# A change to a kernel

A Trainium2 kernel in raw Bass. Each change is traced through the code before it is run; then its result is given, and at the end why.

## The inputs

From the reference program:

~~~python
D_MODEL = 1024
BATCH = 1
SEQ = 1024
DEPTH = 1
DEC_BATCH = 8
DEC_SEQ = 4
PAST_LEN = 8192
PAGE_SIZE = 128
DN_HEADS = 8
DN_HEAD_DIM = 64
DN_WIDTH = DN_HEADS * DN_HEAD_DIM
QKV_DIM = 3 * DN_WIDTH
CONV_W = 4
DN_CHUNK = 64
S5_GROUP_CH = 16
S5_WIDTH = D_MODEL // 2
S5_GROUPS = S5_WIDTH // S5_GROUP_CH
S5_STATE = 64
IN_COLS = QKV_DIM + DN_WIDTH + 2 * DN_HEADS + S5_WIDTH + 2 * D_MODEL
MOE_GROUPS = 4
EXPERTS_PER_GROUP = 8
N_EXPERTS = MOE_GROUPS * EXPERTS_PER_GROUP
TOP_K = 2
EXPERT_FF = 256
RMS_EPS = 1e-6
L2_EPS = 1e-6
kernel_name = 'hybrid_gdn_s5_hmoe_step'
~~~

The reference program's inputs, by name, type and shape:

~~~text
x_prompt: float32 [1, 1024, 1024]
x_sample: float32 [8, 4, 1024]
state_conv: float32 [1, 8, 3, 1536]
state_delta: float32 [1, 8, 8, 64, 64]
state_ssm_re: float32 [1, 8, 32, 64]
state_ssm_im: float32 [1, 8, 32, 64]
norm_mix_w: float32 [1, 1024]
w_in: float32 [1, 1024, 4624]
conv_w: float32 [1, 4, 1536]
a_log: float32 [1, 8]
dt_bias: float32 [1, 8]
head_norm_w: float32 [1, 64]
w_a_up: float32 [1, 512, 1024]
s5_lambda_re: float32 [1, 32, 64]
s5_lambda_im: float32 [1, 32, 64]
s5_log_step: float32 [1, 32]
s5_b_re: float32 [1, 32, 64, 16]
s5_b_im: float32 [1, 32, 64, 16]
s5_c_re: float32 [1, 32, 16, 64]
s5_c_im: float32 [1, 32, 16, 64]
s5_d: float32 [1, 512]
w_glu: float32 [1, 512, 512]
w_b_up: float32 [1, 512, 1024]
w_o: float32 [1, 1024, 1024]
norm_ffn_w: float32 [1, 1024]
w_router_coarse: float32 [1, 1024, 4]
w_router_fine: float32 [1, 1024, 32]
w_expert_up: float32 [1, 32, 1024, 512]
w_expert_down: float32 [1, 32, 256, 1024]
norm_final_w: float32 [1024]
~~~

## The kernel

This version passes the check below. Parts that the changes do not touch are left out, as marked.

~~~python
from contextlib import ExitStack
import concourse.bass as bass
from concourse import mybir
F32 = mybir.dt.float32
I32 = mybir.dt.int32
ALU = mybir.AluOpType
ACT = mybir.ActivationFunctionType
AX = mybir.AxisListType.X
D = 1024
SEQ = 1024
NB, TS = 8, 4
NS = NB * TS
NT = SEQ + NS
KD = D // 128
TT_ = (NT + 127) // 128
# ... lines 16 to 26 left out
L = 8
K5 = SEQ // L
KS = K5 + NB
NG, EG = 4, 8
E = NG * EG
FF = 256
EPS = 1e-6
NTILE = (2 * NT + E * 127) // 128
# ... lines 35 to 45 left out
        self.eng, self.sem, self.n = eng, sem, 0
# ... lines 47 to 50 left out
def hybrid_step(nc, x_p, x_s, st_conv, st_delta, st_re, st_im, norm_mix, w_in, conv_w, a_log, dt_bias, head_norm,
# ... lines 52 to 55 left out
    with ctx:
        def sb(name, shape, dt=F32):
            return ctx.enter_context(nc.sbuf_tensor(name, shape, dt))
        def dram(name, shape, dt=F32):
            return nc.dram_tensor(name, shape, dt, kind="Internal").ap()
        def sem(name):
            return ctx.enter_context(nc.semaphore(name))
# ... lines 63 to 69 left out
        na_d = dram("na_d", (HP, 2, NC_, HC, HC))
        gc_d = dram("gc_d", (H, SEQ))
        beta_d = dram("beta_d", (H, SEQ))
        gs_d = dram("gs_d", (2, TS, NB, H))
# ... lines 74 to 81 stand in the diff
        head_ones = sb("head_ones", [128, 128])
        head_sel = sb("head_sel", [H, HP, 128])
# ... lines 84 to 90 left out
        def at(off, *dims):
            n = 1
            for d in dims:
                n *= d
            v = arena[:, off:off + n]
            if len(dims) == 2:
                return v.rearrange("p (a b) -> p a b", a=dims[0])
            if len(dims) == 3:
                return v.rearrange("p (a b c) -> p a b c", a=dims[0], b=dims[1])
            return v
# ... lines 101 to 126 left out
        X = [at(r, GA, KS), at(r + GA * KS, GA, KS)]
# ... lines 128 to 201 left out
        x1 = at(q, TT_, D)
# ... lines 203 to 212 left out
        xg = [at(q2 + i * D, D) for i in range(2)]
        xgT = [at(q2 + 2048 + i * D, KD, 128) for i in range(2)]
        yo = [at(q2 + 4096 + i * D, D) for i in range(2)]
# ... lines 216 to 218 left out
        assert q2 + 7680 <= q - 4096
        JF = at(q - 4096, D)
# ... lines 221 to 231 stand in the diff
        WB = at(q, D)
        q += D
        off = [q]
        def small(*dims):
            n = 1
            for d in dims:
                n *= d
# ... lines 239 to 247 stand in the diff
        zero = sb("zero", [128, 128])
        te_i = sb("te_i", [1, NTILE + 1], I32)
        NOV = NTILE - E
        SKIP = 8192.0
        pos, y_pos = small(2, TT_), small(TT_)
# ... lines 253 to 259 stand in the diff
        gcP = sb("gcP", [128, 2, C])
        dlB = sb("dlB", [128, HP, NC_])
# ... lines 262 to 264 left out
        st = sb("st", [128, 8])
        P = ctx.enter_context(nc.psum_tensor("P", [128, 8, 512], F32))
# ... lines 267 to 272 left out
        s_job = sem("s_job")
        s_jev = sem("s_jev")
        s_6 = sem("s_6")
        s_6f = sem("s_6f")
# ... lines 277 to 337 left out
        s_z = [sem("s_z0"), sem("s_z1")]
# ... lines 339 to 346 left out
        s_gt = [sem("s_gt0"), sem("s_gt1")]
        s_ya = sem("s_ya")
        s_yf = sem("s_yf")
        s_mix = sem("s_mix")
        s_wo = sem("s_wo")
        s_xr = [sem("s_xr0"), sem("s_xr1")]
        s_x = [sem(f"s_xt{i}") for i in range(3)] + s_z + s_gt + s_xr
# ... lines 354 to 358 left out
        s_h2d = [sem("s_h2d0"), sem("s_h2d1")]
        s_h2s = [s_ygd, s_U]
        H2S = [16 * L * 4, 16 * L]
        s_io = sem("s_io")
        s_ex = sem("s_ex")
        s_exa = sem("s_exa")
        s_M = sem("s_M")
        s_pos = sem("s_pos")
        s_zid = sem("s_zid")
        s_sct = sem("s_sct")
        s_idn = sem("s_idn")
        s_idx = sem("s_idx")
        s_te = sem("s_te")
        s_yz = sem("s_yz")
        s_wd = [sem(f"s_wd{i}") for i in range(NWE)]
        s_xg = [sem("s_xg0"), sem("s_xg1")]
# ... lines 375 to 377 left out
        s_dn = sem("s_dn")
        s_yoa = sem("s_yoa")
# ... lines 380 to 395 stand in the diff
        s_qsd = [sem("s_qsd0"), sem("s_qsd1")]
        s_inv = sem("s_inv")
# ... lines 398 to 411 left out
        JOBS = [("u", j) for j in range(4)] + [("z", j) for j in range(4)] + [("g", j) for j in range(8)]
        N_JOBS_S5 = len(JOBS)
        J_W, J_Y = 5, 12
        AB = len(JOBS)
# ... lines 416 to 419 left out
        N_JOBS = len(JOBS)
# ... lines 421 to 427 left out
        def post1(m):
            return JOBS[m] if AB < m < N_JOBS_QKV else None
        def f_tile(m):
            kind, hp = JOBS[m]
# ... lines 432 to 442 stand in the diff
        def KZ_COUNT(m):
            return sum(kind != "q" for kind, _ in JOBS[AB + 1:m + 1])
        n7_scan = N7_X + N7_Y + 1 + 12 + sum({"q": 1 + 1, "k": 1 + 2 + 2 + 1, "v": 1 + 2 + 1}[k] for k, _ in
                                       JOBS[AB + 1:N_JOBS_QKV]) + 2 * HP
        def N7_R(i):
            return n7_scan + NC_ + 2 * HP + i + 1
        def expert_tiles(eng, run):
            run(0, E)
            eng.wait_ge(s_te, 1)
            count = eng.value_load(te_i[0:1, NTILE:NTILE + 1], min_val=0, max_val=NTILE)
# ... lines 453 to 459 stand in the diff
        @block.gpsimd
        def _(pool):
# ... lines 462 to 479 left out
            pool.sem_inc(s_yz, 1)
            for b in range(2):
                link(pool.memset(stage[b].rearrange("p (s k) -> p s k", s=L)[:, 0:L - TS, K5:KS], 0.0))
            pl = Count(pool, s_pool)
# ... lines 484 to 486 left out
            pool.sem_inc(s_HB, 1)
# ... lines 488 to 490 left out
            pool.sem_inc(s_kzz, 1)
# ... lines 492 to 505 left out
            for hp in TB_ORDER:
# ... lines 507 to 511 left out
                pool.sem_inc(s_tbz, 1)
# ... lines 513 to 515 left out
            pool.sem_inc(s_tbz, 1)
            pool.wait_ge(s_jev, N_JOBS)
# ... lines 518 to 520 left out
            pool.sem_inc(s_rings, 1)
            for c in range(NC_):
                for ring, src, q, used in ((KB, KN, 1, s_wT), (VB, VN, 0, s_vu), (KDr, KN, 2, s_ou)):
                    if c >= 2:
                        pool.wait_ge(used, c - 1)
                    for b in range(2):
                        h = slice(64 * b, 64 * b + 64)
                        ins = pool.tensor_tensor(ring[c % 2][h, :, h], src[h, :, c, :],
                                                 N1[h, q, :, c].unsqueeze(2).broadcast_to([64, HP, 64]), ALU.mult)
                        if b == 0:
                            pl(ins)
                    ins.then_inc(s_kb, 1)
                    pool.wait_ge(s_kb, 3 * c + 1 + (KB, VB, KDr).index(ring))
# ... lines 534 to 542 stand in the diff
                pool.wait_ge(s_pos, i + 1)
# ... lines 544 to 586 stand in the diff
            def bank6():
                if n6[0]:
                    pe.wait_ge(s_6f, n6[0])
                n6[0] += 1
                return P[:, 6, :]
# ... lines 592 to 596 left out
            def job(n, between=None):
# ... lines 598 to 605 left out
                for k in range(KD):
# ... lines 607 to 609 left out
                    if l:
                        m.then_inc(s_job, 1)
# ... lines 612 to 615 left out
            pe.transpose(bank6()[:, 0:65], PARN[0:65, :], ident[0:65, 0:65]).then_inc(s_6, 1)
            def first_job(j, k0):
# ... lines 618 to 622 left out
                if (j, k0) == (NBK - 1, 4):
                    m.then_inc(s_job, 1)
            for i in range(TT_):
# ... lines 626 to 628 left out
                pe.wait_ge(s_6f, max(i, 1))
# ... lines 630 to 825 left out
            def first(q):
# ... lines 827 to 942 left out
            def places(i):
# ... lines 944 to 950 left out
                m.then_inc(s_6, 1)
# ... lines 952 to 972 left out
            def gathered(i):
                pe.wait_ge(s_xg[i % 2], 16 * (i // 2 + 1))
# ... lines 975 to 979 left out
            def down(i):
                pe.wait_ge(s_hat, i + 1)
                pe.wait_ge(s_wd[i % NWE], 16 * (i // NWE + 1))
                if i >= 2:
                    pe.wait_ge(s_yoa, i - 1)
                    pe.wait_ge(s_yov, i - 1)
                b = 2 + 2 * (i % 2)
                for o in range(2):
                    for k in range(2):
# ... lines 989 to 998 stand in the diff
                    pe.wait_ge(s_xgT6, i + 1)
                    pe.wait_ge(s_xgT7, i + 1)
                    if i >= 2:
                        pe.wait_ge(s_ha, i - 1)
                    for k in range(KD):
                        m = pe.matmul(P[:, i % 2, :], xgT[i % 2][:, k, :], WU[i % NWE][:, k, :], start=k == 0,
                                      stop=k == KD - 1)
# ... lines 1006 to 1011 stand in the diff
                    bank = bank6()
                    for k in range(2):
                        m = pe.transpose(bank[:, 128 * k:128 * k + 128], hact[i % 2][:, 128 * k:128 * k + 128], ident)
                    m.then_inc(s_6, 1)
                down(hi - 1)
# ... lines 1017 to 1034 stand in the diff
            n6 = [0]
            def bank6():
                n6[0] += 1
                dve.wait_ge(s_6, n6[0])
                return P[:, 6, :]
            def read6(ins):
                ins.then_inc(s_6f, 1)
                dve.wait_ge(s_6f, n6[0])
            for d in range(2):
                link(dve.memset(CTp[d], 0.0))
            dve.sem_inc(s_ctz, 1)
            read6(dve.tensor_copy(par[:], bank6()[:, 0:65]))
            def h_tile(i):
# ... lines 1048 to 1050 left out
                dve.wait_ge(s_6, 2 + i)
                dve.tensor_tensor(hT[:, :, 128 * i:128 * i + n], v,
                                  par[:, W_MIX:W_MIX + KD].unsqueeze(2).broadcast_to([128, KD, n]),
                                  ALU.mult).then_inc(s_6f, 1)
                dve.wait_ge(s_6f, 2 + i)
# ... lines 1056 to 1102 left out
            bk = bank6()
# ... lines 1104 to 1113 left out
            small = (sq[:, 2, :], sq[:, 3, :])
# ... lines 1115 to 1208 left out
            def y_evict(a):
                if a % 2 == 0:
                    bk = bank6()
                else:
                    dve.wait_ge(s_7, N7_X + a // 2 + 1)
                    bk = P[:, 7, :]
                for b in range(2):
                    g = 2 * a + b
                    ins = dve.scalar_tensor_tensor(Y5[:, g, :], U[:, g, :], Dt[:, g:g + 1], bk[:, b * KS:(b + 1) * KS],
# ... lines 1218 to 1280 left out
            for n in QSTEPS:
# ... lines 1282 to 1284 left out
                if post1(m):
# ... lines 1286 to 1289 left out
                    for i in range(1, 4):
# ... lines 1291 to 1293 left out
                        ins = dve.scalar_tensor_tensor(sa, sr[:, :, i:i + TS], wcol, sa, ALU.mult, ALU.add)
# ... lines 1295 to 1313 left out
                if post1(m):
                    kind, hp = JOBS[m]
                    if kind != "q":
                        for q in (0, 2):
                            bk = bank6().rearrange("p (c f) -> p c f", c=4)
# ... lines 1319 to 1335 left out
            bk = bank6().rearrange("p (q a b c) -> p q a b c", q=4, a=HP, b=2)
# ... lines 1337 to 1399 left out
            for c in range(NC_):
                dve.wait_ge(s_vu, c + 1)
                dve.tensor_copy(vn[c % 2].rearrange("p a b -> p (a b)"), P[:, c % 2, :]).then_inc(s_vn, 1)
                link(dve.tensor_tensor(Sd, S2[c % 2], dlB[:, :, c].unsqueeze(2).broadcast_to([128, HP, 128]), ALU.mult))
                bk = bank6()
# ... lines 1405 to 1407 left out
                dve.sem_inc(s_6f, 1)
# ... lines 1409 to 1411 left out
                if n == 6 * TS - 1:
                    dve.sem_inc(s_so, 1)
# ... lines 1414 to 1418 left out
            dve.sem_inc(s_os, 1)
# ... lines 1420 to 1436 left out
            dve.sem_inc(s_mix, 1)
            link(dve.memset(lg, 0.0))
            link(dve.memset(lf, 0.0))
            def router(i):
                n = rows(i)
                read6(dve.tensor_copy(h2T[i % 2][:, 0:4, 0:n], bank6().rearrange("p (k t) -> p k t", k=4)[:, :, 0:n]))
                bk = bank6()
                link(dve.tensor_copy(lg[0:n, i, :], bk[0:n, 0:NG]))
# ... lines 1445 to 1450 stand in the diff
            link(dve.memset(Pfx[:, 0, :], 0.0))
            def first_largest(o, v, top, scratch, highest, n):
                link(dve.scalar_tensor_tensor(scratch, v, top, desf[:, 0:n], ALU.is_equal, ALU.mult))
                link(dve.tensor_reduce(highest, scratch, AX, ALU.max))
# ... lines 1455 to 1477 left out
            def places(i):
                bk = bank6()
                link(dve.tensor_scalar(sc32[:, 0, :], bk[:, 0:E], 128.0, SKIP, ALU.is_ge, ALU.mult))
                ins = dve.tensor_tensor(slot[:, i, :], bk[:, 0:E], e_slot, ALU.add)
                if i < TT_ - 1:
                    read6(ins)
                else:
                    link(ins)
                    read6(dve.tensor_copy(cnt, bk[:, E:2 * E]))
                link(dve.tensor_tensor(slot[:, i, :], slot[:, i, :], sc32[:, 0, :], ALU.add))
                for j in range(2):
                    link(dve.tensor_tensor(sc32[:, j, :], slot[:, i, :], g(E12[j])[:, i, :], ALU.mult))
# ... lines 1490 to 1495 stand in the diff
                b = 2 * (i % 3)
                a = 4 * (i % 2)
                if i >= 2:
                    places(i - 2)
# ... lines 1500 to 1505 stand in the diff
                                  xr[i % 2][0:n, :].rearrange("p (a b) -> p a b", a=2), ALU.add).then_inc(s_x1, 1)
                dve.wait_ge(s_sq3, 2 * (i + 1))
                link(dve.reciprocal(st[0:n, a + 3:a + 4], st[0:n, a + 2:a + 3]))
                if i == 0:
                    dve.wait_ge(s_wb, 48)
                if i >= 2:
                    dve.wait_ge(s_h2d[i % 2], 32 * (i // 2))
                    dve.wait_ge(s_h2s[i % 2], H2S[i % 2] + 16 * (i // 2))
# ... lines 1514 to 1534 stand in the diff
                link(dve.tensor_scalar(tiles, tiles, 1.0, 0.0, ALU.subtract, ALU.max))
                link(dve.tensor_tensor_scan(incl, ones[:, 0:E], tiles, 0.0, ALU.mult, ALU.add))
                link(dve.tensor_tensor(before, incl, tiles, ALU.subtract))
# ... lines 1538 to 1561 left out
            def gathered(i):
                bk = bank6()
                if i >= 2:
                    dve.wait_ge(s_up, i - 1)
                dve.tensor_copy(xgT[i % 2][:, 0:4].rearrange("p a b -> p (a b)"), bk).then_inc(s_xgT6, 1)
                dve.wait_ge(s_xgT6, i + 1)
                dve.sem_inc(s_6f, 1)
            def down(i):
# ... lines 1570 to 1580 stand in the diff
                        gathered(i + 1)
# ... lines 1582 to 1588 stand in the diff
                        owners(1)
                        tile_table()
                    if i in (3, 4):
# ... lines 1592 to 1603 stand in the diff
                    dve.tensor_copy(hactT[i % 2].rearrange("p a b -> p (a b)"), bk[:, 0:2 * 128]).then_inc(s_hat, 1)
                    dve.wait_ge(s_hat, i + 1)
                    dve.sem_inc(s_6f, 1)
# ... lines 1607 to 1636 stand in the diff
            n7 = [0]
# ... lines 1638 to 1651 left out
            def send(sems, *copies):
                b = nstg[0] % 2
                for dst, src in copies:
                    act.dma_start(dst, src).then_inc(sems[b], 16)
# ... lines 1656 to 1661 left out
            def evacuate(n, func):
                act.wait_ge(s_job, n + 1)
                o = stage_free()
                b = NBK * (n % 2)
                act.activation(blocks3(o[:, 0:NT]), P[:, b:b + NBK, 0:TBK], func).then_inc(s_jev, 1)
# ... lines 1667 to 1675 left out
            for i in range(TT_):
                n = rows(i)
                a = 4 * (i % 2)
                act.wait_ge(s_x[i], 16)
                if i >= 2:
                    act.wait_ge(s_xs, i - 1)
                act.activation(xsq[0:n, :], xt[i][0:n, :], ACT.Square, accum_out=st[0:n, a:a + 1]).then_inc(s_xsq, 1)
# ... lines 1683 to 1706 left out
            bk = bank7()
# ... lines 1708 to 1712 left out
            bk = bank7().rearrange("p (q a c) -> p q a c", q=4, a=8)
# ... lines 1714 to 1716 left out
            for q in range(4):
                for b in range(2):
                    h = slice(64 * b, 64 * b + 64)
                    ins = act.activation(CTp[q % 2][h, 8 * (q // 2):8 * (q // 2) + 8, b, :], bk[h, q], ACT.Copy,
                                         scale=(1.0, -1.0)[q % 2])
# ... lines 1722 to 1761 left out
            bk = bank7()
# ... lines 1763 to 1799 left out
            for n in QSTEPS:
                m = n - 1
                if post1(m):
# ... lines 1803 to 1819 left out
                    act.activation(acc[:, SEQ:NT].rearrange("p (n t) -> p n t", n=NB), sr[:, :, 0:TS], ACT.Copy,
                                   scale=wcol).then_inc(s_raw, 1)
# ... lines 1822 to 1843 left out
                def natural(m, q):
                    kind, hp = JOBS[m]
                    bk = bank7().rearrange("p (c f) -> p c f", c=4)
# ... lines 1847 to 1852 left out
                if post1(m):
                    bk = bank7()
# ... lines 1855 to 1885 left out
                if post1(m):
                    bk = bank7()
# ... lines 1888 to 1913 left out
            def w_chunk(c):
                act.activation(wT[c % 2].rearrange("p a b -> p (a b)"), bank7(), ACT.Copy, scale=-1.0).then_inc(s_wT, 1)
                act.wait_ge(s_wT, c + 1)
                act.sem_inc(s_7f, 1)
            def blocks(q):
                act.wait_ge(s_db, q + 1)
                act.activation(Td[q % 2].rearrange("p (a c) i -> p a (c i)", a=2), P[:, 2 * (q % 2):2 * (q % 2) + 2, :],
                               ACT.Copy).then_inc(s_dr, 1)
# ... lines 1922 to 1927 left out
            def squares(t):
                for hp in range(HP):
                    act.activation(SQ2[t][:, hp, :], QT[:, hp, TBK * t:TBK * t + TBK], ACT.Square).then_inc(s_sq2, 1)
            def roots(t):
                for hp in range(HP):
                    act.activation(SQ2[t][:, hp, :], SQ2[t][:, hp, :], ACT.Exp, scale=-0.5).then_inc(s_rn2, 1)
            act.wait_ge(s_rings, 1)
            w_chunk(0)
            for c in range(NC_):
# ... lines 1937 to 1939 left out
                act.activation(QT[:, :, 64 * c:64 * c + 64], P[:, 2 + c % 2, 0:256].rearrange("p (a b) -> p a b", a=HP),
                               ACT.Copy).then_inc(s_oc, 1)
# ... lines 1942 to 1955 left out
            for t in (1, 2):
                for hp in range(HP):
                    read7(act.activation(SQ2[t][:, hp, :], bank7()[:, 0:TBK], ACT.Ln, scale=1.0 / DH, bias=cst[:, 0:1]))
                roots(t)
            def h2_tile(i):
# ... lines 1961 to 1966 stand in the diff
                if i >= 1:
# ... lines 1968 to 1971 left out
                act.activation(junk[0:n, :], x1[0:n, i, :], ACT.Square, accum_out=st[0:n, a:a + 1]).then_inc(s_sq3, 1)
# ... lines 1973 to 1983 stand in the diff
                    act.wait_ge(s_up, i - 1)
                act.activation(xgT[i % 2][:, 4:8].rearrange("p a b -> p (a b)"), bk, ACT.Copy).then_inc(s_xgT7, 1)
                act.wait_ge(s_xgT7, i + 1)
                act.sem_inc(s_7f, 1)
            def down(i):
# ... lines 1989 to 2000 stand in the diff
                        act.wait_ge(s_ha, i - 1)
                    act.activation(gact[i % 2], P[:, i % 2, 0:FF], ACT.Silu).then_inc(s_ga, 1)
                    if i + 1 < hi:
                        gathered(i + 1)
# ... lines 2005 to 2025 stand in the diff
        def _(sp):
            def weights(n):
                if n >= NWR:
                    sp.wait_ge(s_job, n - NWR + 1)
# ... lines 2030 to 2036 left out
            for i in range(TT_):
                src = x_p[0, 128 * i:128 * i + 128, :] if i < 8 else x_s.rearrange("b t d -> (b t) d")
                sp.dma_start(xt[i][0:rows(i), :], src).then_inc(s_x[i], 16)
# ... lines 2040 to 2063 left out
            def cleared(rows_, count):
                sp.wait_ge(s_yz, 1)
                sp.dma_start(rows_.rearrange("(p t) d -> p (t d)", p=128).rearrange("p (a b) -> p a b", b=128),
                             zero[:].unsqueeze(1).broadcast_to([128, count * D // 128 // 128, 128])).then_inc(s_yz, 16)
            for n in range(8, J_Y + 3):
                weights(n)
                if 9 <= n < 9 + X_PARTS:
                    part = E * 128 // X_PARTS
# ... lines 2072 to 2088 left out
            for n in range(N_JOBS_S5, N_JOBS_QKV):
                weights(n)
# ... lines 2091 to 2100 stand in the diff
                    sp.dma_start(beta_d, G0[32:32 + H, 0:SEQ]).then_inc(s_gcd, 16)
                    for q, rows_ in enumerate((G1[0:H], G0[32:32 + H])):
                        for t in range(TS):
                            sp.dma_start(gs_d[q, t].rearrange("n h -> h n"), rows_[:, SEQ + t:NT:TS],
# ... lines 2105 to 2195 left out
            sp.wait_ge(s_mix, 1)
            for i in range(TT_):
# ... lines 2198 to 2200 left out
                sp.dma_start(xr[i % 2][0:rows(i), :], src).then_inc(s_xr[i % 2], 16)
                if i == 1:
                    sp.dma_start(WB, norm_ffn.broadcast_to([128, D])).then_inc(s_wb, 16)
                    sp.dma_start(WRr[:, :, 0:NG], w_rc[0].rearrange("(k p) n -> p k n", p=128)).then_inc(s_wb, 16)
                    sp.dma_start(WRr[:, :, NG:NG + E], w_rf[0].rearrange("(k p) n -> p k n", p=128)).then_inc(s_wb, 16)
# ... lines 2206 to 2219 stand in the diff
                e = i if i < E else sp.value_load(te_i[0:1, i:i + 1], min_val=0, max_val=E - 1)
                expert_up(e, b)
# ... lines 2222 to 2225 left out
            for b in range(2):
                sp.wait_ge(s_xg[b], 16)
# ... lines 2228 to 2243 stand in the diff
                sp.wait_ge(sm, sent[sm])
_INS = ['x_prompt', 'x_sample', 'state_conv', 'state_delta', 'state_ssm_re', 'state_ssm_im', 'norm_mix_w', 'w_in',
# ... lines 2246 to 2265 left out
~~~

## The check

Each version is built for the chip and then run in the instruction-level simulator with its race detector on. The run must end, and the outputs must be finite and agree with the reference within bounds. A version can fail by a data race, a semaphore race, a deadlock, NaN or inf, wrong values, a read of memory that it has not written, or a refusal by the build. The simulator fills memory that was never written with NaN and refuses most reads of bytes that still belong to an earlier tile.

## Change 1, to the kernel above

~~~diff
--- before.py
+++ after.py
@@ -74,8 +74,8 @@
         qs_d = dram("qs_d", (3, TS, NB, DN))
         h2_d = dram("h2_d", (NT, D))
         x_d = dram("x_d", (E * 128, D))
-        idx_d = dram("idx_d", (NTILE * 128, 1))
-        y_d = dram("y_d", (NTILE * 128, D))
+        idx_d = dram("idx_d", (NTILE * 128, 2))
+        acc_d = dram("acc_d", (NT, D))
         os_d = dram("os_d", (TS, NB, DN))
         shift_id = sb("shift_id", [128, 128 + (L - 1) * GC])
         ident = shift_id[:, 0:128]
@@ -221,11 +221,9 @@
         q += 9216
         h2T = [at(q + i * D, KD, 128) for i in range(2)]
         WRr = at(q + 2048, KD, 36)
-        yg = [at(i * D, D) for i in range(2 * TT_)]
         xr = [at(q + 2336 + i * D, D) for i in range(2)]
         h2 = [at(q + 4384 + i * D, D) for i in range(2)]
         yout = [at(q + 4384 + i * D, D) for i in range(4)]
-        DG = h2T[0]
         junk = yout[2]
         WF = at(q + 8480, D)
         q += 9504
@@ -239,9 +237,9 @@
             off[0] += n
             return at(off[0] - n, *dims)
         lg, lf = small(TT_, NG), small(TT_, NG, EG)
-        m4, p4, ohg, sc4 = small(TT_), small(TT_), small(TT_, NG), small(TT_, NG)
+        m4, p4, ohg, sc4, ex5 = small(TT_), small(TT_), small(TT_, NG), small(TT_, NG), small(TT_, NG + 1)
         fs, fm, oh8, sc8 = small(TT_, EG), small(TT_, EG), [small(TT_, EG) for _ in range(2)], small(TT_, EG)
-        m8, w12, e2 = [small(TT_) for _ in range(2)], [small(TT_) for _ in range(2)], small(TT_)
+        m8, tokw, e2 = [small(TT_) for _ in range(2)], small(TT_, 2, 2), small(TT_)
         E12 = [small(TT_, NG, EG) for _ in range(2)]
         Mt, Pfx, slot, sc32 = small(TT_, E), small(TT_, E), small(TT_, E), small(TT_, E)
         tot, tiles, incl, before, cnt, e_slot = [small(E) for _ in range(6)]
@@ -253,7 +251,8 @@
         pos_i, ypos_i, idx_i, tok_i, des_i = [small(n).bitcast(I32) for n in (2 * TT_, 2 * TT_, NTILE, TT_, NTILE)]
         pos_i = pos_i.rearrange("p (a b) -> p a b", a=2)
         ypos_i = ypos_i.rearrange("p (a b) -> p a b", a=2)
-        tokf, desf, tilef, idx_n, o_te = small(TT_), small(EG), small(NTILE), small(128)[0:NTILE], small(NOV)
+        tokf, desf, tilef, idx_n, o_te = small(TT_), small(EG), small(NTILE), small(128, 2)[0:NTILE], small(NOV)
+        wc = small(NTILE)
         assert off[0] <= ARENA, off[0]
         PX = sb("PX", [128, 4, 2, C])
         N1 = sb("N1", [128, 4, HP, NC_])
@@ -380,16 +379,15 @@
         s_yov = sem("s_yov")
         s_yod = [sem("s_yod0"), sem("s_yod1")]
         s_yg = [sem(f"s_yg{i}") for i in range(3)]
-        s_acc = sem("s_acc")
+        s_mw = sem("s_mw")
         s_sqf = sem("s_sqf")
         s_yout = sem("s_yout")
         s_yst = [sem("s_yst0"), sem("s_yst1")]
         s_wf = sem("s_wf")
         s_out4 = s_yst + [s_wo, s_wf]
         STORED = (0, 0, 16, 16)
-        GDEPTH = 5
-        s_yg5 = s_yg + s_h2d
-        GATHERED = [0, 0, 0] + [32 * ((TT_ + 1 - b) // 2) for b in range(2)]
+        s_land = s_yg + s_x[0:3] + s_gt + [s_z[1]]
+        LANDED = [0, 0, 0, 16, 16, 16, 16, 16, 32]
         s_hat = sem("s_hat")
         s_xgT6 = sem("s_xgT6")
         s_xgT7 = sem("s_xgT7")
@@ -432,11 +430,6 @@
             return {"q": 0, "k": HP, "v": 2 * HP}[kind] + hp
         def rows(i):
             return min(128, NT - 128 * i)
-        ORDER = [TT_ - 1] + list(range(TT_ - 1))
-        def summed_by_pe(p):
-            return p % 2 == 1
-        def bank_sum(p):
-            return P[:, 2 * (p // 2):2 * (p // 2) + 2, :]
         w_view = w_in[0].rearrange("(k p) n -> p k n", p=128)
         def QK_COUNT(m):
             return sum(kind != "v" for kind, _ in JOBS[AB + 1:m + 1])
@@ -453,7 +446,7 @@
             for lo in range(E, NTILE, TGROUP):
                 with eng.If(count > lo):
                     run(lo, lo + TGROUP)
-        X_PARTS, Z_PARTS = 4, 8
+        X_PARTS = 4
         EARLY = NWE
         sent = {}
         block = ctx.enter_context(nc.Block())
@@ -534,9 +527,16 @@
             pool.wait_ge(s_mix, 1)
             pl(pool.iota(tok_i[:], pattern=[[128, TT_]], base=0, channel_multiplier=1))
             pl(pool.iota(des_i[:], pattern=[[1, NTILE]], base=0, channel_multiplier=0))
-            pl(pool.memset(idx_n[:], 0.0))
+            pl(pool.memset(idx_n[:], SKIP))
             pool.sem_inc(s_io, 1)
-            pool.wait_ge(s_yz, 1 + 16 * (X_PARTS + Z_PARTS))
+            pool.wait_ge(s_yz, 1 + 16 * X_PARTS)
+            def owner_rows(i, table, limit):
+                n = rows(i)
+                for j in range(2):
+                    pool.indirect_dma_start(idx_d, bass.IndirectOffsetOnAxis(table[0:n, j, i:i + 1], 0),
+                                            tokw[0:n, i, j, :], None, bounds_check=limit - 1, oob_is_err=False
+                                            ).then_inc(s_sct, 16)
+            pool.wait_ge(s_zid, 16)
             for i in range(TT_):
                 n = rows(i)
                 pool.wait_ge(s_h2, i + 1)
@@ -544,43 +544,47 @@
                 for j in range(2):
                     pool.indirect_dma_start(x_d, bass.IndirectOffsetOnAxis(pos_i[0:n, j, i:i + 1], 0), h2[i % 2][0:n, :],
                                             None, bounds_check=E * 128 - 1, oob_is_err=False).then_inc(s_h2d[i % 2], 16)
+                if i >= 1:
+                    pool.wait_ge(s_mw, i)
+                    owner_rows(i - 1, pos_i, E * 128)
             for b in range(2):
                 pool.wait_ge(s_h2d[b], 32 * ((TT_ + 1 - b) // 2))
-            def further_rows():
-                pool.wait_ge(s_zid, 16)
-                for b in range(2):
-                    pool.wait_ge(s_h2s[b], H2S[b] + 16 * ((TT_ + 1 - b) // 2))
-                for i in range(TT_):
-                    n = rows(i)
-                    for j in range(2):
-                        pool.indirect_dma_start(idx_d, bass.IndirectOffsetOnAxis(ypos_i[0:n, j, i:i + 1], 0),
-                                                tokf[0:n, i:i + 1], None).then_inc(s_sct, 16)
-                pool.wait_ge(s_idx, 1)
+            def tile_rows(i):
+                if i >= 2:
+                    pool.wait_ge(s_xgT7, i - 1)
+                    pool.wait_ge(s_xgT6, i - 1)
+                if i < E:
+                    pool.dma_start(xg[i % 2], x_d[128 * i:128 * i + 128, :]).then_inc(s_xg[i % 2], 16)
+                else:
+                    pool.indirect_dma_start(xg[i % 2], None, h2_d, bass.IndirectOffsetOnAxis(idx_i[:, i:i + 1], 0),
+                                            bounds_check=NT - 1, oob_is_err=False).then_inc(s_xg[i % 2], 16)
+            def add_rows(i):
+                pool.wait_ge(s_yoa, i + 1)
+                pool.wait_ge(s_yov, i + 1)
+                if i >= 1:
+                    pool.wait_ge(s_yod[(i - 1) % 2], 16 * ((i - 1) // 2 + 1))
+                pool.indirect_dma_start(acc_d, bass.IndirectOffsetOnAxis(idx_i[:, i:i + 1], 0), yo[i % 2], None,
+                                        bounds_check=NT - 1, oob_is_err=False, compute_op=ALU.add
+                                        ).then_inc(s_yod[i % 2], 16)
             def run(lo, hi):
                 if lo == E:
-                    further_rows()
+                    for b in range(2):
+                        pool.wait_ge(s_h2s[b], H2S[b] + 16 * ((TT_ + 1 - b) // 2))
+                    for i in range(TT_):
+                        owner_rows(i, ypos_i, NTILE * 128)
+                    pool.wait_ge(s_idx, 2)
                 for i in range(lo, hi):
-                    if i >= 2:
-                        pool.wait_ge(s_xgT7, i - 1)
-                        pool.wait_ge(s_xgT6, i - 1)
-                    if i < E:
-                        pool.dma_start(xg[i % 2], x_d[128 * i:128 * i + 128, :]).then_inc(s_xg[i % 2], 16)
-                    else:
-                        pool.indirect_dma_start(xg[i % 2], None, h2_d, bass.IndirectOffsetOnAxis(idx_i[:, i:i + 1], 0)
-                                                ).then_inc(s_xg[i % 2], 16)
-                for b in range(2):
-                    pool.wait_ge(s_yod[b], 16 * hi // 2)
+                    tile_rows(i)
+                    if i == 1:
+                        pool.wait_ge(s_mw, TT_)
+                        owner_rows(TT_ - 1, pos_i, E * 128)
+                        pool.wait_ge(s_zid, 16 * (1 + TT_))
+                        pool.wait_ge(s_idx, 1)
+                    if i >= lo + 4:
+                        add_rows(i - 4)
+                for i in range(hi - 4, hi):
+                    add_rows(i)
             expert_tiles(pool, run)
-            for p, i in enumerate(ORDER):
-                n = rows(i)
-                if p >= GDEPTH and summed_by_pe(p - GDEPTH):
-                    pool.wait_ge(s_job, N_JOBS + (p - GDEPTH) // 2 + 1)
-                elif p >= GDEPTH:
-                    pool.wait_ge(s_acc, (p - GDEPTH) // 2 + 1)
-                for j in range(2):
-                    pool.indirect_dma_start(yg[2 * i + j][0:n], None, y_d,
-                                            bass.IndirectOffsetOnAxis(ypos_i[0:n, j, i:i + 1], 0)
-                                            ).then_inc(s_yg5[p % GDEPTH], 16)
         @block.tensor
         def _(pe):
             n6, n7 = [0], [0]
@@ -989,10 +993,15 @@
                         m = pe.matmul(P[:, b + o, :], hactT[i % 2][:, k, :], WD[i % NWE][:, k, 512 * o:512 * o + 512],
                                       start=k == 0, stop=k == 1)
                 m.then_inc(s_dn, 1)
+            def owners_transposed(loaded):
+                pe.wait_ge(s_idn, loaded)
+                bank = bank6()
+                for a in range(2):
+                    m = pe.transpose(bank[:, NTILE * a:NTILE * a + NTILE], idx_n[:, :, a], ident[0:NTILE, 0:NTILE])
+                m.then_inc(s_6, 1)
             def run(lo, hi):
                 if lo == E:
-                    pe.wait_ge(s_idn, 16)
-                    pe.transpose(bank6()[:, 0:NTILE], idx_n[:], ident[0:NTILE, 0:NTILE]).then_inc(s_6, 1)
+                    owners_transposed(32)
                 gathered(lo)
                 for i in range(lo, hi):
                     pe.wait_ge(s_w[i % NWE], up_count(i))
@@ -1006,6 +1015,8 @@
                     m.then_inc(s_up, 1)
                     if i + 1 < hi:
                         gathered(i + 1)
+                    if i == 1:
+                        owners_transposed(16)
                     if i > lo:
                         down(i - 1)
                     pe.wait_ge(s_ha, i + 1)
@@ -1017,18 +1028,6 @@
                 pe.wait_ge(s_yoa, hi)
                 pe.wait_ge(s_yov, hi)
             expert_tiles(pe, run)
-            pe.wait_ge(s_mix, 2)
-            for p, i in enumerate(ORDER):
-                if not summed_by_pe(p):
-                    continue
-                for o in range(2):
-                    pe.matmul(bank_sum(p)[:, o, :], ident, x1[:, i, 512 * o:512 * o + 512], start=True, stop=False)
-                pe.wait_ge(s_yg5[p % GDEPTH], GATHERED[p % GDEPTH] + 32 * (p // GDEPTH + 1))
-                for j in range(2):
-                    for o in range(2):
-                        m = pe.matmul(bank_sum(p)[:, o, :], DG[:, 2 * (p // 2) + j, :], yg[2 * i + j][:, 512 * o:512 * o + 512],
-                                      start=False, stop=j == 1)
-                m.then_inc(s_job, 1)
         @block.vector
         def _(dve):
             link = Count(dve, s_dve)
@@ -1445,6 +1444,8 @@
                 read6(dve.tensor_copy(lf[0:n, i].rearrange("p a b -> p (a b)"), bk[0:n, NG:NG + E]))
             dve.wait_ge(s_io, 1)
             link(dve.tensor_copy(tokf, tok_i[:]))
+            for j in range(2):
+                link(dve.tensor_copy(tokw[:, :, j, 0], tokf))
             link(dve.tensor_copy(tilef, des_i[:]))
             link(dve.tensor_scalar(desf, tilef[:, 0:EG], -1.0, float(EG), ALU.mult, ALU.add))
             link(dve.tensor_scalar(e_slot, tilef[:, 0:E], 128.0, None, ALU.mult))
@@ -1490,6 +1491,20 @@
                 link(dve.tensor_reduce(pos[:, :, i], sc32[:, 0:2, :], AX, ALU.add))
                 dve.tensor_copy(pos_i[:, :, i], pos[:, :, i]).then_inc(s_pos, 1)
                 dve.wait_ge(s_pos, i + 1)
+            def gaps(i):
+                c = slice(i, i + 1)
+                link(dve.tensor_tensor(ex5[:, i, 0:NG], lg[:, i, :], m4[:, c].broadcast_to([128, NG]), ALU.subtract))
+                dve.tensor_tensor(ex5[:, i, NG:NG + 1], m8[1][:, c], m8[0][:, c], ALU.subtract).then_inc(s_ex, 1)
+                dve.wait_ge(s_ex, i + 1)
+            def mixing_weights(i):
+                c = slice(i, i + 1)
+                second = ex5[:, i, NG:NG + 1]
+                dve.wait_ge(s_exa, i + 1)
+                link(dve.tensor_reduce(p4[:, c], ex5[:, i, 0:NG], AX, ALU.add))
+                link(dve.scalar_tensor_tensor(p4[:, c], second, 1.0, p4[:, c], ALU.add, ALU.mult))
+                link(dve.reciprocal(tokw[:, i, 0, 1:2], p4[:, c]))
+                dve.tensor_tensor(tokw[:, i, 1, 1:2], tokw[:, i, 0, 1:2], second, ALU.mult).then_inc(s_mw, 1)
+                dve.wait_ge(s_mw, i + 1)
             g = lambda t: t.rearrange("p t g e -> p t (g e)")
             for i in range(TT_):
                 n = rows(i)
@@ -1500,6 +1515,7 @@
                 if i >= 1:
                     router(i - 1)
                     choose(i - 1)
+                    gaps(i - 1)
                 dve.wait_ge(s_wt, i + 1)
                 dve.wait_ge(s_xr[i % 2], 16 + 16 * (i // 2 + 1))
                 dve.tensor_tensor(x1[0:n, i, :].rearrange("p (a b) -> p a b", a=2), P[0:n, b:b + 2, :],
@@ -1514,21 +1530,14 @@
                     dve.wait_ge(s_7, N7_R(i - 2))
                 dve.scalar_tensor_tensor(h2[i % 2][0:n, :], x1[0:n, i, :], st[0:n, a + 3:a + 4], WB[0:n, :], ALU.mult,
                                          ALU.mult).then_inc(s_h2, 1)
+                if i >= 1:
+                    mixing_weights(i - 1)
             places(TT_ - 2)
             router(TT_ - 1)
             choose(TT_ - 1)
             places(TT_ - 1)
-            bc = lambda t, n: t.unsqueeze(2).broadcast_to([128, TT_, n])
-            dve.tensor_tensor(sc4, lg, bc(m4, NG), ALU.subtract).then_inc(s_ex, 1)
-            dve.tensor_tensor(m8[1], m8[1], m8[0], ALU.subtract).then_inc(s_ex, 1)
-            dve.wait_ge(s_ex, 2)
-            def mixing_weights():
-                dve.wait_ge(s_exa, 2)
-                link(dve.tensor_reduce(p4, sc4, AX, ALU.add))
-                link(dve.tensor_scalar(e2, m8[1], 1.0, None, ALU.add))
-                link(dve.tensor_tensor(p4, p4, e2, ALU.mult))
-                link(dve.reciprocal(w12[0], p4))
-                link(dve.tensor_tensor(w12[1], w12[0], m8[1], ALU.mult))
+            gaps(TT_ - 1)
+            mixing_weights(TT_ - 1)
             def further_tiles():
                 link(dve.tensor_scalar(tiles, cnt, 1 / 128, 63.5 / 128, ALU.mult, ALU.add))
                 link(dve.tensor_scalar(tiles, tiles, MAGIC, MAGIC, ALU.add, ALU.subtract))
@@ -1570,11 +1579,16 @@
                 dve.wait_ge(s_dn, i + 1)
                 if i >= 2:
                     dve.wait_ge(s_yod[i % 2], 16 * (i // 2))
-                dve.tensor_copy(yo[i % 2][:, 512:1024], P[:, 3 + 2 * (i % 2), :]).then_inc(s_yov, 1)
+                dve.tensor_scalar(yo[i % 2][:, 512:1024], P[:, 3 + 2 * (i % 2), :], wc[:, i:i + 1], None,
+                                  ALU.mult).then_inc(s_yov, 1)
+            def owners_of_rows():
+                bk = bank6()
+                link(dve.tensor_copy(idx_i[:], bk[:, 0:NTILE]))
+                read6(dve.tensor_copy(wc, bk[:, NTILE:2 * NTILE]))
+                dve.sem_inc(s_idx, 1)
             def run(lo, hi):
                 if lo == E:
-                    read6(dve.tensor_copy(idx_i[:], bank6()[:, 0:NTILE]))
-                    dve.sem_inc(s_idx, 1)
+                    owners_of_rows()
                 gathered(lo)
                 for i in range(lo, hi):
                     if i + 1 < hi:
@@ -1582,7 +1596,7 @@
                     dve.wait_ge(s_ga, i + 1)
                     dve.tensor_tensor(hact[i % 2], gact[i % 2], P[:, i % 2, FF:2 * FF], ALU.mult).then_inc(s_ha, 1)
                     if i == 1:
-                        mixing_weights()
+                        owners_of_rows()
                         further_tiles()
                     if i == 2:
                         owners(0)
@@ -1592,12 +1606,6 @@
                         result_rows(i - 3)
                     if i == 4:
                         dve.sem_inc(s_te, 1)
-                    if i == 6:
-                        for p in range(1, TT_, 2):
-                            for j in range(2):
-                                m = dve.tensor_scalar(DG[:, 2 * (p // 2) + j, :], ident, w12[j][:, ORDER[p]:ORDER[p] + 1], None,
-                                                      ALU.mult)
-                        m.then_inc(s_mix, 1)
                     if i > lo:
                         down(i - 1)
                     bk = bank6()
@@ -1607,30 +1615,15 @@
                 down(hi - 1)
             expert_tiles(dve, run)
             dve.wait_ge(s_wf, 16)
-            def combine(p):
-                i = ORDER[p]
+            for i in range(TT_):
                 n = rows(i)
-                dve.wait_ge(s_yg5[p % GDEPTH], GATHERED[p % GDEPTH] + 32 * (p // GDEPTH + 1))
-                o = x1[0:n, i, :]
-                link(dve.scalar_tensor_tensor(o, yg[2 * i][0:n], w12[0][0:n, i:i + 1], o, ALU.mult, ALU.add))
-                dve.scalar_tensor_tensor(o, yg[2 * i + 1][0:n], w12[1][0:n, i:i + 1], o, ALU.mult,
-                                         ALU.add).then_inc(s_acc, 1)
-            def normed(p):
-                i = ORDER[p]
-                n = rows(i)
-                a = 4 * (p % 2)
-                dve.wait_ge(s_sqf, 2 * (p + 1))
+                a = 4 * (i % 2)
+                dve.wait_ge(s_sqf, 2 * (i + 1))
                 link(dve.reciprocal(st[0:n, a + 3:a + 4], st[0:n, a + 2:a + 3]))
-                if p >= 4:
-                    dve.wait_ge(s_out4[p % 4], STORED[p % 4] + 16 * (p // 4))
-                o = bank_sum(p).rearrange("p a b -> p (a b)") if summed_by_pe(p) else x1[0:n, i, :]
-                dve.scalar_tensor_tensor(yout[p % 4][0:n], o, st[0:n, a + 3:a + 4], WF[0:n, :], ALU.mult,
+                if i >= 4:
+                    dve.wait_ge(s_out4[i % 4], STORED[i % 4] + 16 * (i // 4))
+                dve.scalar_tensor_tensor(yout[i % 4][0:n], x1[0:n, i, :], st[0:n, a + 3:a + 4], WF[0:n, :], ALU.mult,
                                          ALU.mult).then_inc(s_yout, 1)
-            for p in range(0, TT_, 2):
-                combine(p)
-                if p > 0:
-                    normed(p - 1)
-                normed(p)
         @block.scalar
         def _(act):
             link = Count(act, s_act)
@@ -1961,6 +1954,9 @@
                 m = rows(i)
                 read7(act.activation(h2T[i % 2][:, 4:8, 0:m], bank7().rearrange("p (k t) -> p k t", k=4)[:, :, 0:m],
                                      ACT.Copy))
+            def exponentials(i):
+                act.wait_ge(s_ex, i + 1)
+                act.activation(ex5[:, i, :], ex5[:, i, :], ACT.Exp).then_inc(s_exa, 1)
             for i in range(TT_):
                 n = rows(i)
                 a = 4 * (i % 2)
@@ -1973,11 +1969,13 @@
                 act.wait_ge(s_sq3, 2 * i + 1)
                 act.activation(st[0:n, a + 2:a + 3], st[0:n, a:a + 1], ACT.Sqrt, scale=1.0 / D,
                                bias=cst[0:n, 0:1]).then_inc(s_sq3, 1)
+                if i >= 1:
+                    exponentials(i - 1)
+                    if i < TT_ - 1:
+                        act.preload_act_table_set("sqrt_and_others")
             h2_tile(TT_ - 1)
-            act.wait_ge(s_ex, 1)
-            act.activation(sc4, sc4, ACT.Exp).then_inc(s_exa, 1)
-            act.wait_ge(s_ex, 2)
-            act.activation(m8[1], m8[1], ACT.Exp).then_inc(s_exa, 1)
+            exponentials(TT_ - 1)
+            act.preload_act_table_set("silu_and_others")
             def gathered(i):
                 bk = bank7()
                 if i >= 2:
@@ -1989,12 +1987,17 @@
                 act.wait_ge(s_dn, i + 1)
                 if i >= 2:
                     act.wait_ge(s_yod[i % 2], 16 * (i // 2))
-                act.activation(yo[i % 2][:, 0:512], P[:, 2 + 2 * (i % 2), :], ACT.Copy).then_inc(s_yoa, 1)
-                act.wait_ge(s_yoa, i + 1)
-                act.wait_ge(s_yov, i + 1)
-                act.dma_start(y_d[128 * i:128 * i + 128, :], yo[i % 2]).then_inc(s_yod[i % 2], 16)
+                act.wait_ge(s_idx, 1 if i < E else 2)
+                act.activation(yo[i % 2][:, 0:512], P[:, 2 + 2 * (i % 2), :], ACT.Copy, scale=wc[:, i:i + 1]).then_inc(s_yoa, 1)
+            def owners_loaded(scattered):
+                act.wait_ge(s_sct, scattered)
+                act.dma_start(idx_n[:], idx_d.rearrange("(t p) a -> t p a", p=128)).then_inc(s_idn, 16)
             def run(lo, hi):
+                if lo == E:
+                    owners_loaded(16 * 4 * TT_)
                 gathered(lo)
+                if lo == 0:
+                    owners_loaded(16 * 2 * TT_)
                 for i in range(lo, hi):
                     act.wait_ge(s_up, i + 1)
                     if i >= 2:
@@ -2005,21 +2008,16 @@
                     if i > lo:
                         down(i - 1)
                 down(hi - 1)
-            act.wait_ge(s_yz, 1 + 16 * (X_PARTS + Z_PARTS))
             expert_tiles(act, run)
-            for p, i in enumerate(ORDER):
+            act.preload_act_table_set("sqrt_and_others")
+            for i in range(TT_):
                 n = rows(i)
-                a = 4 * (p % 2)
-                if summed_by_pe(p):
-                    act.wait_ge(s_job, N_JOBS + p // 2 + 1)
-                    o = bank_sum(p).rearrange("p a b -> p (a b)")
-                else:
-                    act.wait_ge(s_acc, p // 2 + 1)
-                    o = x1[0:n, i, :]
-                if p >= 2:
-                    act.wait_ge(s_yout, p - 1)
-                act.activation(JF[0:n, :], o, ACT.Square, accum_out=st[0:n, a:a + 1]).then_inc(s_sqf, 1)
-                act.wait_ge(s_sqf, 2 * p + 1)
+                a = 4 * (i % 2)
+                act.wait_ge(s_land[i], LANDED[i] + 16)
+                if i >= 2:
+                    act.wait_ge(s_yout, i - 1)
+                act.activation(JF[0:n, :], x1[0:n, i, :], ACT.Square, accum_out=st[0:n, a:a + 1]).then_inc(s_sqf, 1)
+                act.wait_ge(s_sqf, 2 * i + 1)
                 act.activation(st[0:n, a + 2:a + 3], st[0:n, a:a + 1], ACT.Sqrt, scale=1.0 / D,
                                bias=cst[0:n, 0:1]).then_inc(s_sqf, 1)
         @block.sync
@@ -2091,10 +2089,6 @@
                 if n == AB:
                     sp.dma_start(abp[:, 0:1], a_log.rearrange("a h -> h a")).then_inc(s_abp, 16)
                     sp.dma_start(abp[:, 1:2], dt_bias.rearrange("a h -> h a")).then_inc(s_abp, 16)
-                if AB < n <= AB + Z_PARTS:
-                    part = (NTILE - E) * 128 // Z_PARTS
-                    first = 128 * E + part * (n - AB - 1)
-                    cleared(y_d[first:first + part], part)
                 if n == AB + 3:
                     sp.wait_ge(s_ab, 4)
                     sp.dma_start(gc_d, gc_row[0:H, :]).then_inc(s_gcd, 16)
@@ -2206,14 +2200,18 @@
                     expert_up(0, 0)
                     expert_down(0, 0)
                     expert_down(1, 1)
+                if i == 0:
+                    sp.wait_ge(s_io, 1)
+                    sp.dma_start(idx_d.rearrange("(t p) a -> t p a", p=128), idx_n[:]).then_inc(s_zid, 16)
                 if i >= 1:
                     sp.wait_ge(s_h2, i)
                     sp.dma_start(h2_d[128 * i - 128:128 * i, :], h2[(i - 1) % 2]).then_inc(s_h2s[(i - 1) % 2], 16)
+                    sp.wait_ge(s_zid, 16)
+                    sp.dma_start(acc_d[128 * i - 128:128 * i, :], x1[:, i - 1, :]).then_inc(s_zid, 16)
             sp.wait_ge(s_h2, TT_)
             sp.dma_start(h2_d[128 * (TT_ - 1):NT, :], h2[(TT_ - 1) % 2][0:rows(TT_ - 1), :]).then_inc(s_h2s[(TT_ - 1) % 2], 16)
+            sp.dma_start(acc_d[128 * (TT_ - 1):NT, :], x1[0:rows(TT_ - 1), TT_ - 1, :]).then_inc(s_zid, 16)
             sp.dma_start(WF, norm_final.rearrange("(a d) -> a d", a=1).broadcast_to([128, D])).then_inc(s_wf, 16)
-            sp.wait_ge(s_io, 1)
-            sp.dma_start(idx_d.rearrange("(t p) a -> t (p a)", p=128), idx_n[:]).then_inc(s_zid, 16)
             def expert(i):
                 b = i % NWE
                 sp.wait_ge(s_up, i - NWE + 1)
@@ -2228,16 +2226,18 @@
             expert_up(2, 2)
             expert_down(2, 2)
             def run(lo, hi):
-                if lo == E:
-                    sp.wait_ge(s_sct, 16 * 2 * TT_)
-                    sp.dma_start(idx_n[:], idx_d.rearrange("(t p) a -> t (p a)", p=128)).then_inc(s_idn, 16)
                 for i in range(max(lo, EARLY), hi):
                     expert(i)
+                for b in range(2):
+                    sp.wait_ge(s_yod[b], 16 * hi // 2)
             expert_tiles(sp, run)
-            for p, i in enumerate(ORDER):
-                sp.wait_ge(s_yout, p + 1)
+            for i in range(TT_):
+                n = rows(i)
+                sp.dma_start(x1[0:n, i, :], acc_d[128 * i:128 * i + n, :]).then_inc(s_land[i], 16)
+            for i in range(TT_):
+                sp.wait_ge(s_yout, i + 1)
                 dst = y_p[0, 128 * i:128 * i + 128, :] if i < 8 else y_s.rearrange("b t d -> (b t) d")
-                sp.dma_start(dst, yout[p % 4][0:rows(i), :]).then_inc(s_out4[p % 4], 16)
+                sp.dma_start(dst, yout[i % 4][0:rows(i), :]).then_inc(s_out4[i % 4], 16)
             for b in range(4):
                 sp.wait_ge(s_out4[b], STORED[b] + 16 * ((TT_ + 3 - b) // 4))
             for sm in s_cvo:
~~~

### Trace

1. The diff, hunk by hunk.
 - `idx_d` becomes two columns (token, weight); `y_d` goes; `acc_d` (NT, D) comes.
 - `yg` and `DG` go. Small tiles change: `ex5`, `tokw`, `wc` are added, `idx_n` becomes [48, 128, 2], `w12` goes.
 - Semaphores: `s_acc` becomes `s_mw`; `s_yg5`/`GATHERED` become `s_land`/`LANDED`.
 - `ORDER`, `summed_by_pe`, `bank_sum` and `Z_PARTS` go.
 - Pool: `idx_n` is filled with `SKIP`; `owner_rows`, `tile_rows` and `add_rows` are new; the final gathers go.
 - PE: `owners_transposed` runs at `i == 1` and at `lo == E`; the final sums go.
 - DVE: `tokw` column 0, per-tile `gaps` and `mixing_weights`, `down` scaled by `wc`, `owners_of_rows`, a simpler final norm.
 - ACT: `exponentials`, table preloads, scaled `down`, `owners_loaded`; the `y_d` store goes.
 - SP: `idx_d` is initialised at `i == 0`, `acc_d` is seeded from `x1`, `s_yod` is waited, `x1` is reloaded.

2. Sizes. NT = 1056, TT_ = 9 with `rows(8)` = 32, NTILE = 6176 // 128 = 48, E = 32, NOV = 16. The small area grows by 45 (`ex5`) + 36 − 18 (`tokw` against `w12`) + 128 + 48 = 239 words, about 1 KiB. `ARENA` is left out, so the assert cannot be formed. `idx_n[:, :, a]` is [48, 128] with step 2; its transpose is [128, 48], and two of them fill 96 columns of bank 6, which fits.

3. Does `s_zid` mix its increments? SP does the `idx_d` fill (16), then waits `s_zid` 16 before each `acc_d` store for i = 1..8, then does one more. Only the first DMA can bring it to 16, so the pool's wait for 16 is unambiguous. The total is 16 · (1 + 8 + 1) = 160, and the pool waits `16 * (1 + TT_)` = 160. The counts agree.

4. The router loop on pool, DVE and ACT. At pool trip i, `s_pos` i + 1 comes from `places(i)` in DVE trip i + 2 (for the last two tiles, after DVE's loop), and `s_mw` i from `mixing_weights(i - 1)` in DVE trip i. DVE trip i waits `s_h2d` for pool scatter i − 2, which needs `places(i - 2)`, done earlier in that same DVE trip, and `owner_rows(i - 4)`, whose `s_mw` is older still. ACT's `exponentials(i - 1)` needs `s_ex` = i, given by `gaps(i - 1)` before `s_x1` of trip i. At the end, `mixing_weights(8)` follows `exponentials(8)`. Nothing here closes a cycle.

5. Unowned rows. `idx_n` holds 8192 in both columns, so `wc` is 8192 there. Rows of `x_d` without an owner are zero from `cleared`, so the product is 0. Later gathers skip index 8192 and leave finite rows of tile i − 2. `add_rows` skips them by `bounds_check=NT - 1`. No NaN comes from this.

6. Accumulation. The Trainium skill's DMA page states that indices within one accumulating DMA must be unique and that two accumulates on the same bytes need a wait. A tile belongs to one expert and a token goes to an expert at most once, so valid indices are unique. `pool.wait_ge(s_yod[(i - 1) % 2], 16 * ((i - 1) // 2 + 1))` orders successive tiles. The accumulate is issued from GpSimd, as the same page demands.

7. Is the four-tile lag of `add_rows` safe against `down`? ACT trip k does `gathered(k + 1)`, then `down(k - 1)`, which needs `add_rows(k - 3)`. The pool issues that in its trip k + 1, after `tile_rows(k + 1)`, which needs only `gathered(k - 1)`. At k = 31, `down(30)` needs `add_rows(28)`, issued in the tail loop. The lag alone does not stall. `TGROUP` is left out; a value of 4 or more is needed by `range(hi - 4, hi)`.

8. The new block in the pool's loop at `i == 1`. Order on the pool queue: `tile_rows(0)`; `tile_rows(1)`; then `pool.wait_ge(s_mw, TT_)`, `owner_rows(TT_ - 1, ...)`, `pool.wait_ge(s_zid, 160)`, `pool.wait_ge(s_idx, 1)`; only then `tile_rows(2)`. Question: who raises `s_idx` to 1, and does that party need `tile_rows(2)` first?

9. `s_idx` is raised by `dve.sem_inc(s_idx, 1)` in `owners_of_rows`, first called in DVE trip `i == 1` after `hact` of tile 1. It begins with `bank6()`, which waits `s_6` for the PE's `owners_transposed(16)`.

10. PE order. Before the loop: `gathered(0)`, needing `s_xg[0]` ≥ 16. Trip 0: matmuls of tile 0, `gathered(1)` (`s_xg[1]` ≥ 16), then the transposes of `hact`. Trip 1: matmuls, `m.then_inc(s_up, 1)`, then
 `if i + 1 < hi: gathered(i + 1)`
 `if i == 1: owners_transposed(16)`.
 So `gathered(2)` stands before `owners_transposed(16)`. Its first line is `pe.wait_ge(s_xg[i % 2], 16 * (i // 2 + 1))`, which is `s_xg[0]` ≥ 32.

11. Who gives `s_xg[0]` its second 16? The printed increments are in `tile_rows`: tile 0 gives 16, tile 2 gives the next. SP only waits, at `sp.wait_ge(s_xg[b], 16)`, consistent with a count that starts from zero. So the PE waits for `tile_rows(2)`.

12. The cycle: pool waits `s_idx` 1 before `tile_rows(2)`; `s_idx` needs DVE's read of the bank; that needs PE's `owners_transposed(16)`; the PE stands in `gathered(2)` waiting for `tile_rows(2)`. DVE does not escape either: its trip 1 begins with `gathered(2)`, whose `bank6()` waits for the PE's transposes of tile 2. ACT stands in its own `gathered(2)` at trip 1, ahead of `down(0)`.

13. Could a queue step over its wait? The skill lets the PE pull weight loads ahead of matmuls, but matmuls start in program order, and a semaphore wait holds the later instructions of its stream. The pool's wait likewise precedes the DMA that it would issue. No other printed line raises `s_idx` or `s_xg`.

14. Remaining places. `owners_loaded(288)` on ACT sits after `gathered(0)`; its 18 scatters end with the pool's `owner_rows(8)`, which stands before the `s_idx` wait, so the load completes and is not part of the cycle. The second scatter into `idx_d` follows `s_idx` 1, so it does not race with the first load. `s_yod` on SP: 16 · 32 / 2 = 256 per slot, matching 16 tiles each. Other uses of `s_z[1]`, on which the last entry of `LANDED` rests, are left out.

15. Weighing. The stall of steps 8 to 12 is met at expert tile 2 on every schedule, since all four queues are in order and no count varies with the data. Open items (`ARENA`, `LANDED`, `TGROUP`) are only possible faults, and the last two matter only after tile 2. The forecast is that pool, PE, DVE and ACT will wait on each other for ever, early in the expert loop.

Verdict before the run: it deadlocks (chance of passing: 4 in 100).

### Result

The version deadlocked.

~~~text
DeadlockException: Deadlock detected!
simulate(): machine quiescent with 5 timeline(s) still parked — deadlock:
  Core 0: PE waits for PL, PL waits for DVE, DVE waits for PE.
  The program has branches, so an instruction said to be still to come may never run.
  Core 0: PE is stuck at I-4504 (EventSemaphore, just before kernel.py:981): s_xg0 (Sem221) is 16 and must be >= 32. PL I-582 (DMACopy, kernel.py:557) would add 16, but comes 1 instruction after I-581, where PL is stuck; 22 more instructions would add to it.
  Core 0: PL is stuck at I-581 (EventSemaphore, just before kernel.py:557): s_idx (Sem215) is 0 and must be >= 1. DVE I-8838 (EventSemaphore, just before kernel.py:1542) would add 1, but comes 6 instructions after I-8827, where DVE is stuck; 1 more instruction would add to it.
  Core 0: DVE is stuck at I-8827 (EventSemaphore, just before kernel.py:1575): s_6 (Sem110) is 118 and must be >= 119. PE I-4508 (Matmult, kernel.py:981) would add 1, but comes 4 instructions after I-4504, where PE is stuck; 94 more instructions would add to it.
  Core 0: SP is stuck at I-11998 (DMACopy, kernel.py:2189): s_dn (Sem226) is 0 and must be >= 1. PE I-4522 (Matmult, kernel.py:993) would add 1, but comes 16 instructions after I-4504, where PE is stuck; 47 more instructions would add to it.
  Core 0: ACT is stuck at I-10956 (EventSemaphore, just before kernel.py:1983): s_7 (Sem112) is 133 and must be >= 134. PE I-4512 (Matmult, kernel.py:981) would add 1, but comes 8 instructions after I-4504, where PE is stuck; 45 more instructions would add to it.
~~~

## Trying a fix

Step 12 found this cycle. PL at I-581 needs `s_idx` 1; DVE at I-8827 needs `s_6` 119; PE at I-4504 needs `s_xg0` 32, from PL's I-582. First use of `idx_i` by the pool is `add_rows(0)`, so the wait belongs there.

~~~diff
--- before.py
+++ after.py
@@ -580,4 +580,5 @@
                         owner_rows(TT_ - 1, pos_i, E * 128)
                         pool.wait_ge(s_zid, 16 * (1 + TT_))
+                    if i == 4:
                         pool.wait_ge(s_idx, 1)
                     if i >= lo + 4:
~~~

Tiles 2 to 4 are now issued before the wait, so `gathered(2)` and then `owners_transposed(16)` can run, and `s_idx` 1 still precedes `add_rows(0)` and the second scatters. A fault may have been hidden: the second `owners_of_rows` writes `idx_i`, which `add_rows(31)` reads. The left-out `TGROUP` and the `LANDED` counts are further risks. Chance of passing: 58 in 100.

The patched version deadlocked.

~~~text
DeadlockException: Deadlock detected!
simulate(): machine quiescent with 16 timeline(s) still parked — deadlock:
  core 0 I-11552: parked on DeviceAcquire { device: Engine { engine: Activation, component: WAIT_STAGE }, role: OTHER, parts: DeviceParts { mask: 65535, mode: 0 } }
  core 0 I-11552: parked on SemWait { wait: SyncWait { sync_type: semaphore, id: 236, ant_name: Some("s_yout"), wait_mode: sem_ge_imm, wait_value: Some(1), wait_reg: None }, receive_overhead_ns: 8 }
  core 0 I-11554: parked on DeviceAcquire { device: Engine { engine: Activation, component: WAIT_STAGE }, role: OTHER, parts: DeviceParts { mask: 65535, mode: 0 } }
  core 0 I-11556: parked on DeviceAcquire { device: Engine { engine: Activation, component: WAIT_STAGE }, role: OTHER, parts: DeviceParts { mask: 65535, mode: 0 } }
[cut]
~~~

### A second try, on top of the first

The first fault is gone: ACT has left the expert loop and stands at I-11552, where `s_yout` must be >= 1, in trip 2 of the final norm. The rest of the message is cut. ACT has passed trips 0 and 1, so `s_sqf` suffices for DVE's trip 0; the likely stop is `link(dve.reciprocal(...))` there. The change put a `link` into `owners_of_rows`, which `run` also calls at `lo == E`, inside `eng.If(count > lo)`. The counter of `link` likely advances while the program is built, whether or not the branch runs. With the branch skipped, `s_dve` stays one below the awaited count. The branch must hold no `link`. The copy to `wc` follows on DVE and `read6` waits for it before `s_idx` rises, so the plain copy of `idx_i` is covered.

~~~diff
--- before.py
+++ after.py
@@ -1585,5 +1585,5 @@
             def owners_of_rows():
                 bk = bank6()
-                link(dve.tensor_copy(idx_i[:], bk[:, 0:NTILE]))
+                dve.tensor_copy(idx_i[:], bk[:, 0:NTILE])
                 read6(dve.tensor_copy(wc, bk[:, NTILE:2 * NTILE]))
                 dve.sem_inc(s_idx, 1)
~~~

Without the `link`, a skipped branch leaves the DVE count right, so the first `reciprocal` should pass and raise `s_yout`. The kernel already lets the last increment of several DVE writes cover the others, as the removed `DG` loop did. Remaining risks are the counts in `LANDED` for the later tiles, the output values, which no run has yet reached, and a possible race on `idx_i` if the branch is taken. Chance of passing: 77 in 100.

The patched version passed the check.

The pass bears out that `link` inside the skipped branch was the second fault. The part of the message that would show where DVE stood is cut, and how `link` counts rests on the left-out lines of `Count`. The patch cures it and gives up no part of the change; no chip ran it. The copy to `idx_i` now leans on DVE finishing its writes in order. "The branch must hold no `link`" is too strong: the skipped path could make up the count. Whether the second write of `idx_i` is ordered behind `add_rows(31)` stays untested, because that branch was skipped.

## Why change 1 failed

Two rules decide the case, and both come from the code.

First, a wait may not stand on a queue ahead of the instruction its increment depends on. Before the change, the Pool waited for `s_idx` only in `further_rows`, after all 32 first tiles were issued, and the PE transposed `idx_n` before `gathered(lo)`. A chip would hang too (not run): the Trainium skill's page on debugging hangs names unsatisfiable semaphore waits as a usual cause.

Second, code inside `eng.If` may not advance a count that code after the branch waits on, unless the skipped path makes up the difference or that code runs only if the branch ran. The count is fixed while the program is built; the increment happens only if the branch runs. The kernel kept to this before: at `lo == E`, DVE's `run` used `read6` and `dve.sem_inc(s_idx, 1)`, and no `link`. The counts on `s_6` and `s_6f` grew in that branch as well, but no printed line of DVE waits on them after the expert loop.

The trace in hindsight. The forecast of a deadlock was right, and steps 8 to 12 decided it. One wording is false: step 15's "pool, PE, DVE and ACT will wait on each other". The cycle holds three, PE, Pool and DVE; ACT only waits for the PE's `s_7`, and SP is parked as well, on `s_dn`.

The trace missed the second deadlock. Step 9 read `owners_of_rows` for its first call and did not ask what its `link` does in the call at `lo == E`, when that branch is skipped.

Step 2 (`ARENA`) and step 14 (`LANDED`) were left open on unprinted lines; the patched version keeps both and passes. Step 7 (`TGROUP`) is not settled by the pass, because the branches beyond tile 31 were skipped. Steps 3 to 7 closed without a fault, and the pass agrees for the first 32 tiles.

To carry over. When a wait is moved into the loop that feeds tiles to other engines, follow its increment back through every queue, and check that none of them first waits for a tile which the waiting queue has yet to issue. When a helper is called inside a run-time branch as well, check that no count it advances is awaited after the branch by code that can run when the branch was skipped, unless the skipped path makes up the difference.
